# A change to a kernel

A Trainium2 kernel in Tile. Each change is traced through the code before it is run; then its result is given, and at the end why.

## The inputs

From the reference program:

~~~python
D_MODEL = 2048
BATCH = 1
SEQ = 256
DEPTH = 1
MIX_WIDTH = D_MODEL
ATTN_WIDTH = MIX_WIDTH // 2
SSM_WIDTH = MIX_WIDTH - ATTN_WIDTH
HEAD_DIM = 64
N_Q_HEADS = ATTN_WIDTH // HEAD_DIM
KV_RATIO = 8
N_KV_HEADS = N_Q_HEADS // KV_RATIO
KV_DIM = N_KV_HEADS * HEAD_DIM
WINDOW = 128
SSM_GROUP = 16
N_SSM_GROUPS = SSM_WIDTH // SSM_GROUP
STATE = 64
IN_COLS = ATTN_WIDTH + 2 * KV_DIM + SSM_WIDTH
D_FF = ((8 * D_MODEL // 3 + 255) // 256) * 256
CONV_WIDTH = 3
EPS = 1e-6
NEG = -1e30
kernel_name = "hybrid_swa_s5_convffn_sandwich_adaln"
_drawn_inputs = setup_inputs
def setup_inputs(seed: int = 0) -> dict:
    key = jax.random.key(seed)
    ks = jax.random.split(key, 32)
    nrm = jax.random.normal
    G, P, H = N_SSM_GROUPS, STATE, SSM_GROUP
    return {
        "x": nrm(ks[0], (BATCH, SEQ, D_MODEL), jnp.float32),
        "c": nrm(ks[1], (BATCH, D_MODEL), jnp.float32),
        "w_ada": nrm(ks[2], (DEPTH, D_MODEL, 6 * D_MODEL), jnp.float32) * (0.5 * D_MODEL ** -0.5),
        "b_ada": nrm(ks[3], (DEPTH, 6 * D_MODEL), jnp.float32) * 0.02,
        "g_pre_mix": 1.0 + 0.1 * nrm(ks[4], (DEPTH, D_MODEL), jnp.float32),
        "g_post_mix": 1.0 + 0.1 * nrm(ks[5], (DEPTH, D_MODEL), jnp.float32),
        "w_in": nrm(ks[6], (DEPTH, D_MODEL, IN_COLS), jnp.float32) * D_MODEL ** -0.5,
        "attn_sinks": nrm(ks[7], (DEPTH, N_Q_HEADS), jnp.float32),
        "lam_re": -0.5 + 0.01 * nrm(ks[8], (DEPTH, G, P), jnp.float32),
        "lam_im": jnp.pi * jnp.arange(P, dtype=jnp.float32)[None, None, :]
                  + 0.01 * nrm(ks[9], (DEPTH, G, P), jnp.float32),
        "log_step": jax.random.uniform(ks[10], (DEPTH, G), jnp.float32,
                                       minval=math.log(1e-3), maxval=math.log(1e-1)),
        "ssm_b_re": nrm(ks[11], (DEPTH, G, P, H), jnp.float32) * (2 * H) ** -0.5,
        "ssm_b_im": nrm(ks[12], (DEPTH, G, P, H), jnp.float32) * (2 * H) ** -0.5,
        "ssm_c_re": nrm(ks[13], (DEPTH, G, H, P), jnp.float32) * 0.5,
        "ssm_c_im": nrm(ks[14], (DEPTH, G, H, P), jnp.float32) * 0.5,
        "ssm_d": nrm(ks[15], (DEPTH, G, H), jnp.float32),
        "w_glu": nrm(ks[16], (DEPTH, SSM_WIDTH, SSM_WIDTH), jnp.float32) * SSM_WIDTH ** -0.5,
        "g_attn_out": 1.0 + 0.1 * nrm(ks[17], (DEPTH, ATTN_WIDTH), jnp.float32),
        "g_ssm_out": 1.0 + 0.1 * nrm(ks[18], (DEPTH, SSM_WIDTH), jnp.float32),
        "w_out": nrm(ks[19], (DEPTH, MIX_WIDTH, D_MODEL), jnp.float32) * MIX_WIDTH ** -0.5,
        "g_pre_ffn": 1.0 + 0.1 * nrm(ks[20], (DEPTH, D_MODEL), jnp.float32),
        "g_post_ffn": 1.0 + 0.1 * nrm(ks[21], (DEPTH, D_MODEL), jnp.float32),
        "w_up": nrm(ks[22], (DEPTH, D_MODEL, 2 * D_FF), jnp.float32) * D_MODEL ** -0.5,
        "conv_w": nrm(ks[23], (DEPTH, CONV_WIDTH, 2 * D_FF), jnp.float32) * CONV_WIDTH ** -0.5,
        "conv_b": nrm(ks[24], (DEPTH, 2 * D_FF), jnp.float32) * 0.01,
        "w_down": nrm(ks[25], (DEPTH, D_FF, D_MODEL), jnp.float32) * D_FF ** -0.5,
    }
def setup_inputs(seed=0):
    import zlib
    import numpy as np
    out = dict(_drawn_inputs(seed))
    spreads = {}
    factors = {'attn_sinks': 3.227, 'lam_re': 8.0, 'conv_b': 7.389}
    for name, (base, spread) in spreads.items():
        noise = np.random.default_rng([zlib.crc32(name.encode()), seed]).standard_normal(out[name].shape)
        drawn = base * np.exp(spread * noise) if base else spread * noise
        out[name] = __import__('jax').numpy.asarray(drawn.astype(out[name].dtype))
    for name, factor in factors.items():
        out[name] = (out[name] * factor).astype(out[name].dtype)
    return out
~~~

## The kernel

This version passes the check below. Parts that the changes do not touch are left out, as marked.

~~~python
import math
from contextlib import ExitStack
import concourse.bass as bass
import concourse.tile as tile
from concourse import mybir
from concourse._compat import with_exitstack
F32 = mybir.dt.float32
F32R = mybir.dt.float32r
AF = mybir.ActivationFunctionType
ALU = mybir.AluOpType
AX = mybir.AxisListType
PSUM = bass.MemoryType.PSUM
DRAM = bass.MemoryType.DRAM
P = 128
D = 2048
KD = D // P
S = 256
FF = 5632
KF = FF // P
HD = 64
T = 8
NC = S // T
NQ = 32
SH = 16
EPS = 1e-6
NEG = -1e30
LATE = 11
DV = (2, 3)
MAGIC = 12582912.0
TWO_PI = 2.0 * math.pi
TP1 = 6.28125
TP2 = 0.0019350051879882812
TP3 = TWO_PI - TP1 - TP2
SH_M, SC_M, GT_M, SH_F, SC_F, GT_F = range(6)
W_AT = (2, 3, 4, 5, 6, 7, 8, 9)
Z_AT = (10, 11, 12, 13, 14, 15)
ON_PE = {(v, m) for v, n in ((SH_M, KD), (GT_M, 10), (SH_F, KD)) for m in range(n)} | {(SC_M, m) for m in (0, 1, 10, 11)}
C1 = {}
_off = 0
for _n, _w in (("cT", 16), ("ident", 128), ("bT", 96), ("g_pre_mix", 16), ("g_pre_ffn", 16), ("g_post_mix", 16), ("g_post_ffn", 16),
               ("g_attn", 8), ("g_ssm", 8), ("sinks", 16), ("lam_re", 32), ("lam_im", 32), ("log_step", 32)):
    C1[_n] = (_off, _w)
    _off += _w
C1W = _off
C1A = C1["lam_re"][0]
def dap(ap, offset, dims):
    return bass.AP(tensor=ap.tensor, offset=ap.offset + offset, ap=[list(d) for d in dims])
@with_exitstack
def decoder_layer(ctx: ExitStack, tc: tile.TileContext, i, out):
    nc = tc.nc
    ctx.enter_context(tc.manual_schedule(engines={mybir.EngineType.SP}))
    V, A, G, PE = nc.vector, nc.scalar, nc.gpsimd, nc.tensor
    class in_order:
        def __init__(self, e):
            self.e, self.last = e, None
        def __getattr__(self, name):
            def call(*args, **kw):
                self.last = self.no_earlier(getattr(self.e, name)(*args, **kw))
                return self.last
            return call
        def no_earlier(self, ins):
            if self.last is not None:
                tc.add_manual_dep(ins.ins, self.last.ins.name, mybir.DependencyInfo(
                    mybir.DependencyClass.NoSync, mybir.DependencyReason.DATA), reason="order")
            return ins
    const = ctx.enter_context(tc.tile_pool(name="const", bufs=1, reuse_waits="tile"))
    rawp = ctx.enter_context(tc.tile_pool(name="rawp", bufs=6, reuse_waits="tile"))
    keep = ctx.enter_context(tc.tile_pool(name="keep", bufs=1, reuse_waits="tile"))
    dram = ctx.enter_context(tc.tile_pool(name="dram", bufs=1, space=DRAM))
    psum = ctx.enter_context(tc.tile_pool(name="psum", bufs=1, space=PSUM))
    def bank(b, name):
        return psum.tile([P, 512], F32, tag=f"b{b}", name=name)
    cnt = [0]
    def raw(src, cols, name, q=None):
        cnt[0] += 1
        t = rawp.tile([P, 2048], F32, tag="raw", name=f"{name}_{cnt[0]}")
        (q or nc.sync).dma_start(t[:, :cols], src)
        return t
    c1 = const.tile([P, C1A], F32, name="c1")
    nc.sync.dma_start(c1, i["consts"][:, :C1A])
    def col(name):
        o_, w_ = C1[name]
        return c1[:, o_:o_ + w_]
    ident = col("ident")
    def ld_x(name, tt):
        t = keep.tile([P, D], F32, tag=f"x{tt}", name=f"{name}{tt}")
        nc.sync.dma_start(t, i["x"][:, tt])
        return t
    x0 = [ld_x("x0", tt) for tt in range(2)]
    stat = const.tile([P, 64], F32, name="stat")
    neg_half = const.tile([P, 2], F32, name="neg_half")
    V.memset(neg_half, -0.5)
    ones = const.tile([P, 32], F32, name="ones")
    V.memset(ones, 1.0)
    sel = const.tile([P, 1], F32, name="sel")
    V.reduce_sum(sel, ident[:, ::32], axis=AX.X)
    csil = const.tile([P, KD], F32, name="csil")
    A.activation(csil, col("cT"), AF.Exp, scale=-1.0)
    V.tensor_scalar_add(csil, csil, 1.0)
    V.reciprocal(csil, csil)
    V.tensor_mul(csil, csil, col("cT"))
    s0 = ExitStack()
    s0.enter_context(tc.manual_schedule(engines={mybir.EngineType.Pool}))
    after = []
    ada = const.tile([P, 6 * KD], F32, name="ada")
    def ada_granule(vec, m, cbc):
        return ada_sum(vec, m, raw(i["w_ada"][vec, m], 2048, f"ada{vec}"), cbc)
    def ada_sum(vec, m, t, cbc):
        dst = ada[:, vec * KD + m:vec * KD + m + 1]
        return nc.vector.tensor_tensor_reduce(t, t, cbc, 1.0, 0.0, ALU.mult, ALU.add, accum_out=dst)
    bp1 = const.tile([P, 6 * KD], F32, name="bp1")
    V.tensor_scalar_add(bp1, col("bT"), 1.0)
    shift = const.tile([P, 2, KD], F32, name="shift")
    scale = const.tile([P, 2, KD], F32, name="scale")
    def ada_mm(ts, ps):
        for v, t in enumerate(ts):
            for kc in range(KD):
                j = kc % 4
                PE.matmul(ps[32 * j:32 * j + 32, v * P:(v + 1) * P], lhsT=csil[:, kc:kc + 1].to_broadcast([P, 32]),
                          rhs=t[:, kc * P:(kc + 1) * P], start=(kc < 4), stop=(kc >= KD - 4), tile_position=(0, 32 * j),
                          skip_group_check=True)
    def ada_cols(part, n, dst):
        for v in range(n):
            PE.matmul(dst[:, v:v + 1], lhsT=part[:, v * P:(v + 1) * P], rhs=sel, start=True, stop=True, skip_group_check=True)
    def rstd_of(dst, sums, width, n):
        V.tensor_scalar(dst, sums, 1.0 / n, EPS, ALU.mult, ALU.add)
        G.tensor_tensor(dst, dst, neg_half[:, :width], ALU.pow)
    def act_scale(dst, src, s_):
        A.activation(dst, src, AF.Copy, scale=s_)
    act = ctx.enter_context(tc.tile_pool(name="act", bufs=1, reuse_waits="tile"))
    s1 = ExitStack()
    s1p = ExitStack()
    p1 = s1.enter_context(tc.tile_pool(name="p1", bufs=1, reuse_waits="tile"))
    p2b = s1.enter_context(tc.tile_pool(name="p2b", bufs=1, reuse_waits="tile"))
    p2 = s1p.enter_context(tc.tile_pool(name="p2", bufs=1, reuse_waits="tile", side="right"))
    hT = [act.tile([P, 8, S], F32, tag=f"A{j}", name=f"hT{j}") for j in range(2)]
    cdiag = p1.tile([P, D], F32, tag="WM", name="cdiag")
# ... lines 138 to 144 left out
    xsq = p1.tile([P, 2, D], F32, tag="Z0", name="xsq")
    czd = p2.tile([P, 2048], F32, tag="X", name="czd")
# ... lines 147 to 149 left out
    t1 = p1.tile([P, 4096], F32, tag="Z1", name="t1")
    t1o = [0]
    def tmp1(*dims):
        n = math.prod(dims)
        t = t1[:, t1o[0]:t1o[0] + n]
        t1o[0] += n
        if len(dims) > 1:
            names = "abcd"[:len(dims)]
            t = t.rearrange(f"p ({' '.join(names)}) -> p {' '.join(names)}", **dict(zip(names, dims)))
        return t
# ... lines 160 to 172 left out
    def norm_rows(dst, r, ps):
        for tt in range(2):
            diag = xsq[:, 0, tt * P:(tt + 1) * P]
            V.tensor_scalar_mul(diag, ident, r[:, tt:tt + 1])
            PE.matmul(ps[:, tt * P:(tt + 1) * P], lhsT=ones[:, :1].to_broadcast([P, P]), rhs=diag, start=True, stop=True)
        A.copy(dst, ps[:, :S])
    norm_rows(rbc, stat[:, 2:4], bank(6, "ps_rn"))
    kdz = keep.tile([P, D], F32, tag="x0", name="kdz")
    cbc = [keep.tile([P, D], F32, tag="x1", name="cbc")]
    KZ = (T - 1) * SH * T
    md = dram.tile([T, SH, 8, P * T], F32, name="md")
    scA, shA, winA = {}, {}, {}
    def ld_ada(k):
        scA[k] = raw(i["w_ada"][SC_M, k], 2048, "scm")
        shA[k] = raw(i["w_ada"][SH_M, k], 2048, "shm")
    def ld_win(k):
        winA[k] = raw(i["w_in_a"][k], 1792, "win")
# ... lines 190 to 200 left out
    pwt = const.tile([P, 3, NQ, T + 1], F32, tag="pw", name="pwt")
    pw = [pwt[:, r] for r in range(3)]
    bb = p1.tile([P, 2, NQ, SH], F32, tag="bb", name="bb")
    QN = 4
    def cmul(dst, p_re, p_im, m_re, m_im, op, tmp, e=V):
        e.tensor_mul(dst, p_re, m_re)
        e.tensor_mul(tmp, p_im, m_im)
        e.tensor_tensor(dst, dst, tmp, op)
    def bp(t):
        return t.unsqueeze(3).to_broadcast([P, QN, T, SH])
    def bm(t):
        return t.unsqueeze(2).to_broadcast([P, QN, T, SH])
    W = p1.tile([P, NQ, 2, P], F32, tag="WM", name="W")
    tmp = tmp1(QN, T, SH)
    wts = {}
    def w_chunk(qc, e=G):
        qs = slice(qc * QN, (qc + 1) * QN)
        wt = wts[qc] = act.tile([P, 2, QN, T, SH], F32, tag=f"B{qc % 2}", name=f"wt{qc}")
        rr_, ri_ = pw[0][:, qs, 1:], pw[1][:, qs, 1:]
        br_, bi_ = bb[:, 0, qs], bb[:, 1, qs]
        cmul(wt[:, 0], bp(rr_), bp(ri_), bm(br_), bm(bi_), ALU.subtract, tmp, e)
        cmul(wt[:, 1], bp(rr_), bp(ri_), bm(bi_), bm(br_), ALU.add, tmp, e)
    def w_turn(qc, q2):
        wt = wts[qc]
        ps = bank(7, "ps_wt")
        for qq in range(2):
            for r in range(2):
                PE.transpose(ps[:, (qq * 2 + r) * P:(qq * 2 + r + 1) * P],
                             wt[:, r, q2 * 2 + qq].rearrange("p a b -> p (a b)"), ident)
        q = qc * QN + q2 * 2
        A.copy(W[:, q:q + 2].rearrange("p a b c -> p (a b c)"), ps)
    bd = p2b.tile([P, 2, NQ, 2 * SH], F32, tag="V", name="bd")
    G.memset(bd, 0.0)
    dd = p2.tile([P, 2, 3 * P], F32, tag="s", name="dd", bufs=2)[:, 0, :P].rearrange("p (a b) -> p a b", a=T)
    G.dma_start(dd, i["d_diag"])
    mask = p2.tile([P, 2 * P], F32, name="mask")
    G.dma_start(mask, i["mask"])
    c_in = czd[:, 0:1024].rearrange("p (a b c) -> p a b c", a=2, b=NQ)
    ld_win(1)
    nc.sync.dma_start(c_in, i["ssm_c"])
    Z = []
    def z_chunk(qc, e, ztmp):
        if qc == 0:
            Z.extend(p1.tile([P, NQ, T, SH], F32, tag=f"Z{r}", name=f"Z{r}") for r in range(2))
        qs = slice(qc * QN, (qc + 1) * QN)
        pr, pi, pn = (pw[r][:, qs, :T] for r in range(3))
        cr_, ci_ = c_in[:, 0, qs], c_in[:, 1, qs]
        cmul(Z[0][:, qs], bp(pr), bp(pi), bm(cr_), bm(ci_), ALU.subtract, ztmp, e)
        cmul(Z[1][:, qs], bp(pn), bp(pr), bm(cr_), bm(ci_), ALU.subtract, ztmp, e)
    Z_AT_G = (10, 11)
    accA = [bank(b, f"accA{b}") for b in range(7)]
    wb = {}
    def ld_winb(k4):
        wb[k4] = raw(i["w_in_b"][k4], 2048, "winb")
    def proj_a(k, cts):
        hk = hT[k // 8][:, k % 8]
        for ct in cts:
            PE.matmul(accA[ct // 2][:, (ct % 2) * S:(ct % 2 + 1) * S], lhsT=winA[k][:, ct * P:(ct + 1) * P], rhs=hk,
                      start=(k == 0 and ct % 2 == 0), stop=(k == KD - 1), skip_group_check=True)
    late_ada = [(v, m) for v in (GT_M, SC_F) for m in range(KD) if (v, m) not in ON_PE]
    late_pairs = [(GT_M, m) for m in range(KD) if (GT_M, m) in ON_PE]
    ada_in, pair_in = [], []
    def ld(n=1):
        for vec, m in late_ada[:n]:
            ada_in.append((vec, m, raw(i["w_ada"][vec, m], 2048, f"ada{vec}")))
        del late_ada[:n]
    def ldp():
        vec, m = late_pairs.pop(0)
        pair_in.append((vec, m, raw(i["w_ada"][vec, m], 2048, f"ada{vec}")))
    scn = keep.tile([P, D], F32, tag="cbc", name="scn")
    a8 = [scn[:, r * 512:(r + 1) * 512].rearrange("p (q r i) -> p q r i", q=NQ, r=2) for r in range(2)]
    adap = {}
    loads = "d d w d d w d w w d p p d p p d p p d p p d p p d g d g d g d g d".split()
    def pump(n=1):
        for what in loads[:n]:
            {"w": lambda: ld_winb(len(wb)), "p": ldp, "d": ld, "g": ld_glu}[what]()
        del loads[:n]
    wg_ = []
    def ld_glu():
        wg_.append(raw(i["w_glu"][len(wg_)], 2048, "wglu"))
    def ada_part(n):
        ps = bank(7, "ps_ada")
        sc, sh = scA.pop(n), shA.pop(n)
        if (SC_M, n) in ON_PE:
            ts = [sh, sc]
        else:
            ts = [sh]
            ada_sum(SC_M, n, sc, cbc[0])
        ada_mm(ts, ps)
        w = len(ts) * P
        part = p2.tile([P, 3 * P], F32, tag="pT", name="part", bufs=2)[:, :w]
        with tc.high_priority():
            A.copy(part, ps[:, :w])
        adap[n] = ps, part, len(ts)
    def h_col(n):
        ps, part, nt = adap.pop(n)
        res = ps[:, 2 * P:2 * P + nt]
        ada_cols(part, nt, res)
        with tc.high_priority():
            hk = hT[n // 8][:, n % 8]
            sc = res[:, 1:2] if nt > 1 else ada[:, SC_M * KD + n:SC_M * KD + n + 1]
            V.tensor_scalar(scale[:, 0, n:n + 1], sc, bp1[:, SC_M * KD + n:SC_M * KD + n + 1],
                            col("g_pre_mix")[:, n:n + 1], ALU.add, ALU.mult)
            V.tensor_add(shift[:, 0, n:n + 1], res[:, 0:1], col("bT")[:, SH_M * KD + n:SH_M * KD + n + 1])
            V.scalar_tensor_tensor(hk, hk, scale[:, 0, n:n + 1], rbc, ALU.mult, ALU.mult)
            A.activation(hk, hk, AF.Identity, bias=shift[:, 0, n:n + 1])
    def powers():
        V.tensor_mul(ang, li, dt)
        V.tensor_scalar(nn, ang, 1.0 / TWO_PI, MAGIC, ALU.mult, ALU.add)
        V.tensor_scalar_add(nn, nn, -MAGIC)
        V.scalar_tensor_tensor(rr, nn, -TP1, ang, ALU.mult, ALU.add)
        V.scalar_tensor_tensor(rr, nn, -TP2, rr, ALU.mult, ALU.add)
# ... lines 313 to 315 left out
        half_pi = const.tile([P, 1], F32, name="half_pi")
# ... lines 317 to 354 left out
    def b_half(n):
        qs = slice(n * NQ // 2, (n + 1) * NQ // 2)
        frb = fr[:, qs].unsqueeze(2).to_broadcast([P, NQ // 2, SH])
        fib = fi[:, qs].unsqueeze(2).to_broadcast([P, NQ // 2, SH])
        cmul(bb[:, 0, qs], b_re[:, qs], b_im[:, qs], frb, fib, ALU.subtract, btmp)
        cmul(bb[:, 1, qs], b_im[:, qs], b_re[:, qs], frb, fib, ALU.add, btmp)
    with tc.manual_schedule(engines={mybir.EngineType.PE}):
        sv = ExitStack()
        sv.enter_context(tc.manual_schedule(engines={mybir.EngineType.DVE, mybir.EngineType.Activation, mybir.EngineType.Pool}))
        for k in range(-1, KD):
            n = k + 1
            turn = W_AT.index(k) if k in W_AT else None
            if 1 < n < KD:
                ld_ada(n)
# ... lines 369 to 374 left out
            if k >= 0:
                proj_a(k, range(3 if k == 0 else 0, 5))
            if n < KD:
                h_col(n)
            if k == -1:
# ... lines 380 to 382 left out
                b_factor()
            elif k == 0:
                b_half(0)
                proj_a(k, range(5, 8))
            if k > 0:
                proj_a(k, range(5, 8))
                if turn is not None:
                    w_turn(turn, 0)
                proj_a(k, range(8, 11))
                if turn is not None:
                    w_turn(turn, 1)
                proj_a(k, range(11, 14))
# ... lines 395 to 416 left out
            if n == W_AT[-1] + 1:
                for g2 in range(2):
                    A.copy(bd[g2 * HD:(g2 + 1) * HD, :, :, g2 * SH:(g2 + 1) * SH], bb[g2 * HD:(g2 + 1) * HD])
                kd = p1.tile([P, P, T], F32, tag="bb", name="kd")
# ... lines 421 to 423 left out
            if n in Z_AT_G:
                if n == Z_AT_G[0]:
                    ztmpg = act.tile([P, QN, T, SH], F32, tag="B0", name="ztmpg")
# ... lines 427 to 430 left out
    def to_row(src):
        cnt[0] += 1
        row = dram.tile(list(src.shape), F32, name=f"row_{cnt[0]}")
        nc.gpsimd.dma_start(row, src)
        return row
    def row_bcast(row, dst):
        nc.gpsimd.dma_start(dst, dap(row, 0, [[0, P], [1, D]]))
        return dst
    c_row = to_row(cbc[0][:1, :])
    def split(hi, lo, src, e="av"):
        (A.copy if e[0] == "a" else V.tensor_copy)(hi, src)
        (V if e[1] == "v" else G).tensor_sub(lo, src, hi.bitcast(F32))
    def proj_held(acc, held, tt, n):
        tk = slice(tt * P, (tt + 1) * P)
        half, n2 = n // 2, n % 2
        for _, kk, nk, hi, lo, wh, wl, of in held:
            if of == half:
                for a_, b_, last in ((hi, wh, False), (hi, wl, False), (lo, wh, True)):
                    PE.matmul(acc[tt * 4 + n], lhsT=a_[:, tk], rhs=b_[:, n2 * 512:(n2 + 1) * 512],
                              start=False, stop=(kk == nk - 1 and last))
    def proj_tokens(acc, kk, nk, hi, lo, wh, wl, half, tts=(0, 1)):
        for tt in tts:
            tk = slice(tt * P, (tt + 1) * P)
            for a_, b_, first, last in ((hi, wh, True, False), (hi, wl, False, False), (lo, wh, False, True)):
                for n2 in range(2):
                    PE.matmul(acc[tt * 4 + half * 2 + n2], lhsT=a_[:, tk], rhs=b_[:, n2 * 512:(n2 + 1) * 512],
                              start=(kk == 0 and first), stop=(kk == nk - 1 and last))
    s1m = ExitStack()
    s1m.enter_context(tc.manual_schedule(engines={mybir.EngineType.PE}))
    free = V, A, G
    V, A, G = (in_order(e) for e in free)
    after.extend((V, A, G))
    def do(n=1):
        after[0].no_earlier(ada_sum(*ada_in.pop(0), cbc[0]))
        pump(n)
    parts = const.tile([P, 3, 2 * P], F32, tag="pw", name="parts")
    pairs, npair = [], [0]
    def pair():
        (vec, m, t0), (_, _, t1) = pair_in.pop(0), pair_in.pop(0)
        ps = bank(7, "ps_ada")
        ada_mm((t0, t1), ps)
        pump(2)
        part = parts[:, npair[0] % 3]
        npair[0] += 1
        A.copy(part, ps[:, :2 * P])
        pairs.append((ps[:, 2 * P:2 * P + 2], part, vec * KD + m))
    def cols():
        res, part, o = pairs.pop(0)
        ada_cols(part, 2, res)
        V.tensor_copy(ada[:, o:o + 2], res)
    accB = []
    def mm_winb(k4, kk):
        if k4 + kk == 0:
            accB.extend(bank(b, f"accB{b}") for b in (5, 6))
        wt = wb[k4]
        k = 4 * k4 + kk
        for ct in range(4):
            PE.matmul(accB[ct // 2][:, (ct % 2) * S:(ct % 2 + 1) * S], lhsT=wt[:, kk * 512 + ct * P:kk * 512 + (ct + 1) * P],
                      rhs=hT[k // 8][:, k % 8], start=(k == 0 and ct % 2 == 0), stop=(k == KD - 1), skip_group_check=True)
    uT = act.tile([P, 2, T, 4, NC], F32, tag="B0", name="uT")
    ud = dram.tile([2, T, SH, 8, 4 * NC], F32, name="ud")
    U = act.tile([P, 2, 8, 4, NC], F32, tag="B1", name="U")
    for b in range(4):
        m4 = 2 * b % 4
        (A.copy if b % 2 == 0 else V.tensor_copy)(
            uT[:, b // 2, ::-1, m4:m4 + 2].rearrange("p j m c -> p m j c"), accA[b].rearrange("p (m c j) -> p m j c", m=2, j=T))
        if b % 2:
            nc.sync.dma_start(ud[b // 2].rearrange("j h g x -> (h g) j x"), uT[:, b // 2].rearrange("p j m c -> p j (m c)"))
    def u_of(g):
        return U[:, g // 32, g % 8, g // 8 % 4]
    kT = p2.tile([P, S], F32, name="kT")
    vT = p2.tile([P, 3 * P], F32, tag="pT", name="vT", bufs=2)[:, :S]
    A.copy(kT, accA[4][:, :S])
    A.copy(vT, accA[4][:, S:])
    qT = p2.tile([P, 8, S], F32, tag="X", name="qT")
    def q_tiles(b, e):
        e(qT[:, 2 * b:2 * b + 2].rearrange("p a b -> p (a b)"), (accA[5], accA[6], *accB)[b])
# ... lines 508 to 511 left out
    vtok = p2.tile([P, 2, P], F32, name="vtok")
    def v_tok():
        ps = bank(4, "ps_vt")
        for tt in range(2):
            PE.transpose(ps[:, tt * P:(tt + 1) * P], vT[:, tt * P:(tt + 1) * P], ident)
        A.copy(vtok.rearrange("p a b -> p (a b)"), ps[:, :2 * P])
# ... lines 518 to 536 left out
    def vt(vb):
        return W[:, vb * 8:vb * 8 + 2].rearrange("p a b c -> p (a b) c")
    def v_bank(vb):
        ps = bank((2, 3, 4, 7)[vb], "ps_v")
        for b4 in range(4):
            for q4 in range(4):
                q, g2 = vb * 8 + (b4 // 2) * 4 + q4, b4 % 2
                PE.matmul(ps[32 * q4:32 * q4 + 32, b4 * P:(b4 + 1) * P], lhsT=u_of(2 * q + g2),
                          rhs=W[:, q, :, g2 * HD:(g2 + 1) * HD], start=True, stop=True, tile_position=(0, 32 * q4),
                          skip_group_check=True)
        V.tensor_copy(vt(vb).rearrange("p (q r) (g s) -> p q r g s", q=2, g=2),
                      ps.rearrange("p (q g r s) -> p q r g s", q=2, g=2, r=2))
    def v_turn(vb):
        if vb == 0:
            Vs.append(p2b.tile([P, NQ, 2, NC], F32, tag="V", name="Vs"))
        ps = bank((2, 3, 4, 7)[vb], "ps_vtr")
        for q2 in range(2):
            for r in range(2):
                PE.transpose(ps[:, (r * 2 + q2) * P:(r * 2 + q2 + 1) * P], vt(vb)[:, q2 * 2 + r], ident)
        A.copy(Vs[0][:, vb * 8:vb * 8 + 8].rearrange("p q r c -> p r q c"), ps.rearrange("p (r q c) -> p r q c", r=2, q=8))
    NB, NI = 4, NC // 4
    st1, st2 = (scn[:, 1024 + r * 512:1536 + r * 512].rearrange("p (q r i) -> p q r i", q=NQ, r=2) for r in range(2))
    steps = [0]
    def scan(n):
        XB = Vs[0].rearrange("p q r (b i) -> p q r b i", b=NB)
        for st in range(steps[0], steps[0] + n):
            if st < NI - 1:
# ... lines 564 to 568 left out
                V.tensor_add(XB[:, :, :, :, i_], s1_, s2_)
            else:
                b_ = st - NI + 2
                c_ = XB[:, :, :, b_ - 1, NI - 1:NI]
# ... lines 573 to 578 left out
    CH = NC // 2
    def x2_half(ch):
        if ch == 0:
            X2.extend(act.tile([P, NQ // 2, 2, 2, NC], F32, tag=t, name=f"X2{t}") for t in ("A0", "B0"))
            for half in range(2):
                G.memset(X2[half], 0.0)
        c0 = max(ch * CH, 1)
        for half in range(2):
            for g2 in range(2):
                rows = slice(g2 * HD, (g2 + 1) * HD)
                (V.tensor_copy if ch and g2 else A.copy)(
                    X2[half][rows, :, :, g2, c0:(ch + 1) * CH],
                    Vs[0][rows, half * 16:half * 16 + 16, :, c0 - 1:(ch + 1) * CH - 1])
    M = []
    def toeplitz():
        M.append(p1.tile([P, 8, P, 8], F32, tag="WM", name="M"))
        for g in range(0, 8, 2):
            nc.sync.dma_start(M[0][:, g:g + 2].rearrange("p g x o -> p (g x o)"),
                              md[:, :, g:g + 2].rearrange("t h g x -> (t h) (g x)"))
    ast = p2.tile([P, 8, 2, 6], F32, name="ast")
    pss, prob, pts = {}, {}, {}
    def att_scores(hp):
        pss[hp] = [bank(((0, 1), (5, 6))[hp > 3 and hp % 2][h2], "ps_s") for h2 in range(2)]
        for qs, ks, os_ in ((slice(0, P), slice(0, P), slice(0, P)), (slice(P, S), slice(0, S), slice(P, 3 * P))):
            for h2 in range(2):
                rows = slice(h2 * HD, (h2 + 1) * HD)
                PE.matmul(pss[hp][h2][:, os_], lhsT=qT[rows, hp, qs], rhs=kT[rows, ks], start=True, stop=True,
                          tile_position=(h2 * HD, 0), skip_group_check=True)
    def att_max(hp):
        if hp > 1 and hp % 3 == 2:
            s_ = prob[hp] = p1.tile([P, 2, 3 * P], F32, tag="bb", name="s_")
        else:
            s_ = prob[hp] = p2.tile([P, 2, 3 * P], F32, tag="s", name="s_", bufs=2)
        st = ast[:, hp]
        for h2 in range(2):
            sink = col("sinks")[:, hp + 8 * h2:hp + 8 * h2 + 1]
            for b, bs in ((0, slice(0, P)), (1, slice(P, 3 * P))):
                V.tensor_tensor_reduce(s_[:, h2, bs], pss[hp][h2][:, bs], mask[:, P - b * P:2 * P], HD ** -0.5, sink, ALU.add, ALU.max,
                                       accum_out=st[:, h2, 4 + b:5 + b])
        V.tensor_scalar_mul(st[:, :, 0:2], st[:, :, 4:6], -1.0)
        for h2 in range(2):
            for b, bs in ((0, slice(0, P)), (1, slice(P, 3 * P))):
                A.activation(s_[:, h2, bs], s_[:, h2, bs], AF.Exp, bias=st[:, h2, b:b + 1], accum_out=st[:, h2, 2 + b:3 + b])
            A.activation(st[:, h2, 4:6], st[:, h2, 0:2], AF.Exp, bias=col("sinks")[:, hp + 8 * h2:hp + 8 * h2 + 1])
    def att_norm(hp):
        st, s_ = ast[:, hp], prob[hp]
        V.tensor_add(st[:, :, 2:4], st[:, :, 2:4], st[:, :, 4:6])
        V.reciprocal(st[:, :, 2:4], st[:, :, 2:4])
        for h2 in range(2):
            for b, bs in ((0, slice(0, P)), (1, slice(P, 3 * P))):
                act_scale(s_[:, h2, bs], s_[:, h2, bs], st[:, h2, 2 + b:3 + b])
    def pv(hp, heads=(0, 1)):
        s_ = prob[hp]
        pT = pts.setdefault(hp, [])
        for h2 in heads:
            psp = bank((4, 3 if hp < 4 else 4 if hp < 6 else 6)[h2], "ps_p")
            for b in range(3):
                PE.transpose(psp[:, b * P:(b + 1) * P], s_[:, h2, b * P:(b + 1) * P], ident)
            pT.append(p2.tile([P, 3 * P], F32, tag="pT", name="pT", bufs=2))
            A.copy(pT[h2], psp[:, :3 * P])
    def att_out(hp):
        pT = pts.pop(hp)
        o = bank(7, "ps_o")
        for tk, kt, pb, first, last in ((slice(0, P), 0, 0, True, True), (slice(P, S), 0, 1, True, False),
                                        (slice(P, S), 1, 2, False, True)):
            for h2 in range(2):
                rows = slice(h2 * HD, (h2 + 1) * HD)
                PE.matmul(o[rows, tk], lhsT=vtok[:, kt, rows], rhs=pT[h2][:, pb * P:(pb + 1) * P], start=first, stop=last,
                          tile_position=(0, h2 * HD), skip_group_check=True)
        A.copy(qT[:, hp], o[:, :S])
    zys = []
    psy = {}
    def y_mu(yb, n4s=range(4)):
        if yb not in psy:
            psy[yb] = bank((2, 3)[yb % 2], "ps_y")
        for n4 in n4s:
            for g4 in range(4):
                g = 4 * (yb * 4 + n4) + g4
                PE.matmul(psy[yb][32 * g4:32 * g4 + 32, n4 * P:(n4 + 1) * P], lhsT=u_of(g), rhs=M[0][:, g % 8, :, g // 8], start=(n4 == 0),
                          stop=False, tile_position=(0, 32 * g4), skip_group_check=True)
    def y_cx(yb, n4s=range(4)):
        if yb == 0 and n4s[0] == 0:
            zys.append(p2b.tile([P, 2, T, 8, SH], F32, tag="V", name="zy"))
# ... lines 662 to 671 left out
    def y_block(yb, n4s=range(4)):
        y_mu(yb, n4s)
        y_cx(yb, n4s)
    def y_out(yb):
        ps = psy.pop(yb)
        n8 = (yb % 2) * 4
        V.tensor_copy(zys[0][:, yb // 2, :, n8:n8 + 4].rearrange("p j n h -> p n j h"),
                      ps.rearrange("p (n j h) -> p n j h", n=4, j=T))
    zTs = []
    def z_part(n):
        if n == 0:
            zTs.append(act.tile([P, 2, 4, NC, T], F32, tag="A1", name="zT"))
        zT = zTs[0]
        ps = bank(n % 2, "ps_z")
        for jj in range(4):
            PE.transpose(ps[:, jj * P:(jj + 1) * P], zys[0][:, n // 2, (n % 2) * 4 + jj].rearrange("p a b -> p (a b)"), ident)
        A.activation(zT[:, n // 2, :, :, (n % 2) * 4:(n % 2) * 4 + 4].rearrange("p a c j -> p (a c) j"),
                     ps.rearrange("p (j m) -> p m j", j=4), AF.Gelu_apprx_tanh)
    third = []
    def att_square(m):
        if m == 0:
            third.append(p2.tile([P, 2, 3 * P], F32, tag="s", name="s_sq", bufs=2).rearrange("p a b -> p (a b)"))
        sq_sum, scr = third[0][:, :S], third[0][:, S:2 * S]
        if m == 0:
            G.tensor_mul(sq_sum, qT[:, m], qT[:, m])
        else:
            G.tensor_mul(scr, qT[:, m], qT[:, m])
            G.tensor_add(sq_sum, sq_sum, scr)
    mh = [None, None]
    ml = [None, None]
    def sum_rows(ps, sq, m=0, first=None, last=None):
        first = m == 0 if first is None else first
        last = m == 7 if last is None else last
        for tt in range(2):
            PE.matmul(ps[:, tt:tt + 1], lhsT=sq[:, tt * P:(tt + 1) * P], rhs=ones[:, :1], start=(first and tt == 0),
                      stop=last, skip_group_check=True)
    def att_highs(m0, m1):
        if m0 == 0:
            mh[0] = [pz.tile([P, S], F32R, tag=f"mh{m}", name="mh0") for m in range(8)]
        for m in range(m0, m1):
            A.activation(mh[0][m], qT[:, m], AF.Copy, scale=col("g_attn")[:, m:m + 1])
    def att_lows(m0, m1):
        if m0 == 0:
            ml[0] = act.tile([P, 8, S], F32R, tag="A0", name="ml0")
        for m in range(m0, m1):
            V.scalar_tensor_tensor(ml[0][:, m], qT[:, m], col("g_attn")[:, m:m + 1], mh[0][m].bitcast(F32), ALU.mult,
                                   ALU.subtract)
    def B(k4, *kks):
        for kk in kks:
            mm_winb(k4, kk)
    do()
    k_half(0)
    do()
    att_scores(0)
    k_half(1)
    att_max(0)
    do(0)
    v_tok()
    B(0, 0, 1)
# ... lines 731 to 733 left out
    att_max(1)
    do(0)
    do(0)
    B(0, 2)
    att_out(0)
# ... lines 739 to 775 left out
    B(3, 2)
    do()
    pv(3)
    B(3, 3)
# ... lines 780 to 790 left out
    y_mu(1)
    do()
    att_max(5)
    y_cx(1)
# ... lines 795 to 799 left out
    cols()
    do()
    pv(4)
    att_max(6)
# ... lines 804 to 811 left out
    cols()
    do()
    y_block(3, (0, 1))
    att_norm(6)
# ... lines 816 to 822 left out
    cols()
    do()
    att_norm(7)
    zf = zTs[0].rearrange("p n m c j -> p (n m) (c j)")
    pair()
    z_part(2)
    cols()
    do()
    z_part(3)
    s1.close()
    s2 = ExitStack()
    hilo = ctx.enter_context(tc.tile_pool(name="hilo", bufs=5, reuse_waits="tile"))
    hilox = s2.enter_context(tc.tile_pool(name="hilox", bufs=3, reuse_waits="tile"))
    pz = s2.enter_context(tc.tile_pool(name="pz", bufs=1, reuse_waits="tile"))
    nhl = [0]
    def hl(src, name, last=False, e="av"):
        nhl[0] += 1
        if nhl[0] == 29:
            both = keep.tile([P, 2, 1024], F32R, tag="cbc", name=f"hl_{name}")
            h, l = both[:, 0], both[:, 1]
        else:
            pool = hilox if not last and (nhl[0] - 1) % 8 > 4 else hilo
            h = pool.tile([P, 1024], F32R, tag="hi", name=f"h_{name}")
            l = pool.tile([P, 1024], F32R, tag="lo", name=f"l_{name}")
        split(h, l, src, e)
        return h, l
    outs_, out_w = [], {}
    def ld_out():
        outs_.append(raw(i["w_out"][len(outs_)], 2048, "wout"))
    def out_hl(n):
        out_w[n // 2, n % 2] = hl(outs_[n // 2][:, (n % 2) * 1024:(n % 2 + 1) * 1024], "wout")
    ssm = act.tile([P, 8, S], F32, tag="B1", name="ssm")
    nrm = const.tile([P, 4, 2], F32, name="nrm")
    psg = {}
    def glu_mm(ct, ks=range(8)):
        if ct not in psg:
            psg[ct] = bank((0, 4, 2, 3)[ct % 4], "ps_g")
        for k in ks:
            PE.matmul(psg[ct][:, :S], lhsT=wg_[ct // 2][:, (ct % 2 * 8 + k) * P:(ct % 2 * 8 + k + 1) * P], rhs=zf[:, k],
                      start=(k == 0), stop=(k == 7))
# ... lines 863 to 871 left out
    for ct in range(8):
        if ct < 6:
            glu_mm(ct + 2)
        sg = pz.tile([P, S], F32, tag="sg", name="sg", bufs=2)
        A.activation(sg, psg.pop(ct)[:, :S], AF.Sigmoid)
        V.tensor_mul(ssm[:, ct], sg, zf[:, ct])
        if ct in (0, 1, 4, 5):
            do()
        for _ in range((0, 2, 0, 1, 1, 2, 0, 0)[ct]):
            ld_out()
        sqs[ct] = pz.tile([P, S], F32, tag="sq0" if ct == 0 else "sq", name="sqs", bufs=1 if ct == 0 else 2)
# ... lines 883 to 893 left out
            V.tensor_scalar_mul(nrm[:, 2], nrm[:, 0], EPS)
        A.activation(sqs[ct], ssm[:, ct], AF.Square)
        if 0 < ct < 7:
            G.tensor_add(sqs[0], sqs[0], sqs[ct])
        for n in ((0,), (1, 2), (3,))[ct - 5] if ct > 4 else ():
            out_hl(n)
    p3 = s2.enter_context(tc.tile_pool(name="p3", bufs=1, reuse_waits="tile"))
    TAIL = 3
    acc = [bank(b, f"mix{b}") for b in range(6)]
    held = []
    def out_proj(k, half):
        wh, wl = out_w.pop((k, half))
        args = (acc, k, KD, mh[k // 8][k % 8], ml[k // 8][:, k % 8], wh, wl, half)
        if k < KD - TAIL:
            proj_tokens(*args)
        else:
            held.append(args)
    out_proj(0, 0)
    out_hl(4)
    sum_rows(psq, sqs[0], 0, True, False)
    out_proj(1, 0)
    out_hl(5)
    sum_rows(psq, sqs[7], 7)
    V.tensor_scalar(nrm[:, 3], psq[:, :2], 1.0 / 1024, EPS, ALU.mult, ALU.add)
    V.tensor_mul(nrm[:, 3], nrm[:, 3], nrm[:, 1])
    G.tensor_tensor(nrm[:, 3], nrm[:, 3], neg_half, ALU.pow)
    diags = []
    for tt in range(2):
        diags.append(p3.tile([P, P], F32, tag="diag", name="diag", bufs=2))
        V.tensor_scalar_mul(diags[tt], ident, nrm[:, 3, tt:tt + 1])
    out_proj(2, 0)
    ps = bank(6, "r_ssm")
    for tt in range(2):
        PE.matmul(ps[:, tt * P:(tt + 1) * P], lhsT=ones[:, :1].to_broadcast([P, P]), rhs=diags[tt], start=True, stop=True)
    r_ssm = p3.tile([P, S], F32, name="r_ssm")
    A.copy(r_ssm, ps[:, :S])
    acc.extend(bank(b, f"mix{b}") for b in (6, 7))
    for k in range(3):
        out_proj(k, 1)
        out_hl(6 + k)
    mh[1] = []
    ml[1] = p3.tile([P, 8, S], F32R, tag="zh", name="ml1")
    def ssm_half(m):
        for mm in (m, m + 1):
            V.scalar_tensor_tensor(ssm[:, mm], ssm[:, mm], col("g_ssm")[:, mm:mm + 1], r_ssm, ALU.mult, ALU.mult)
            mh[1].append(pz.tile([P, S], F32R, tag=f"mh{mm}", name="mh1"))
            split(mh[1][mm], ml[1][:, mm], ssm[:, mm])
    G1 = None
    nw = 9
    for k in range(3, KD):
        while len(outs_) < min(k + 3, KD):
            ld_out()
            ld()
        while nw < min(2 * k + 6, 2 * KD):
            out_hl(nw)
            nw += 1
        out_proj(k, 0)
        out_proj(k, 1)
        if 3 < k < 8:
            ssm_half(2 * k - 8)
        if ada_in:
            do()
        if k == 9:
            x1 = [ld_x("x1", 0)]
        elif k == 13:
            wu0, wu1 = (raw(i["w_up"][0, vg], 2048, "wup") for vg in range(2))
            x1.append(ld_x("x1", 1))
        if G1 is None:
            g1c = p3.tile([P, KD], F32, name="g1c")
            V.tensor_add(g1c, ada[:, GT_M * KD:(GT_M + 1) * KD], bp1[:, GT_M * KD:(GT_M + 1) * KD])
            V.tensor_mul(g1c, g1c, col("g_post_mix"))
            G1 = []
        elif G1 is not None and len(G1) == 0 and k > 6:
            G1 = [dram.tile([P, KD], F32, name="g1_row")]
            nc.sync.dma_start(G1[0], g1c)
        elif G1 is not None and len(G1) == 1:
            G1.append(p3.tile([P, D], F32, name="G1"))
            nc.sync.dma_start(G1[1], dap(G1[0], 0, [[0, P], [1, D]]))
    G1 = G1[1]
    ld(len(late_ada))
    while ada_in:
        do()
    V.tensor_add(scale[:, 1], ada[:, SC_F * KD:(SC_F + 1) * KD], bp1[:, SC_F * KD:(SC_F + 1) * KD])
    V.tensor_mul(scale[:, 1], scale[:, 1], col("g_pre_ffn"))
    def hl_half(wu, half):
        return hl(wu[:, half * 1024:(half + 1) * 1024], "wup", True)
    def hl_up(f, vg):
        wu = raw(i["w_up"][f, vg], 2048, "wup")
        return [hl_half(wu, half) for half in range(2)]
    ups = [[hl_half(wu0, 0), hl_half(wu0, 1)], [hl_half(wu1, 0)]]
    def square_bank(pool, tt, n, acc, o):
        junk = pool.tile([P, 512], F32, tag="junk", name="junk", bufs=1)
        A.activation(junk, acc[tt * 4 + n], AF.Square, accum_out=stat[:, o + n:o + n + 1])
    def gain_bank(tt, n, acc, Gr, prod):
        V.tensor_mul(prod[:, n * 512:(n + 1) * 512], acc[tt * 4 + n], Gr[:, n * 512:(n + 1) * 512])
    def rstd_start(o, eps):
        V.reduce_sum(stat[:, o + 4:o + 5], stat[:, o:o + 3], axis=AX.X)
        V.tensor_scalar(stat[:, o + 4:o + 5], stat[:, o + 4:o + 5], 1.0 / D, eps, ALU.mult, ALU.add)
    def rstd_end(o):
        V.tensor_scalar(stat[:, o + 5:o + 6], stat[:, o + 3:o + 4], 1.0 / D, stat[:, o + 4:o + 5], ALU.mult, ALU.add)
        G.tensor_tensor(stat[:, o + 5:o + 6], stat[:, o + 5:o + 6], neg_half[:, :1], ALU.pow)
    def add_bank(tt, n, prod, dst, o):
        sl = slice(n * 512, (n + 1) * 512)
        V.scalar_tensor_tensor(dst[tt][:, sl], prod[:, sl], stat[:, o + 5:o + 6], x1[tt][:, sl], ALU.mult, ALU.add)
    def finish_rows(pool, tt, acc, Gr, dst, o, eps, store):
        cnt[0] += 1
        prod = rawp.tile([P, D], F32, tag="raw", name=f"prod_{cnt[0]}")
        for n in range(4):
            square_bank(pool, tt, n, acc, o)
            if n == 3:
                rstd_start(o, eps)
                rstd_end(o)
            gain_bank(tt, n, acc, Gr, prod)
        for n in range(4):
            if n < DV[tt]:
                add_bank(tt, n, prod, dst, o)
            else:
                sl = slice(n * 512, (n + 1) * 512)
                A.activation(prod[:, sl], prod[:, sl], AF.Copy, scale=stat[:, o + 5:o + 6])
                G.tensor_add(dst[tt][:, sl], prod[:, sl], x1[tt][:, sl])
            nc.sync.dma_start(store[tt * P:(tt + 1) * P, n * 512:(n + 1) * 512], dst[tt][:, n * 512:(n + 1) * 512])
    h2 = [act.tile([P, 4, 2, S], F32R, tag=t, name=f"h2{t}") for t in ("A1", "A0", "B0", "B1")]
    def h2_of(m):
        return h2[m // 4][:, m % 4, 0], h2[m // 4][:, m % 4, 1]
    prods = [rawp.tile([P, D], F32, tag="raw", name=f"prod{tt}") for tt in range(2)]
    psx = {}
    def x_turn(tt, n):
        psx[tt, n] = bank(tt * 4 + n, "ps_x2")
        for kk in range(4):
            k = n * 4 + kk
            PE.transpose(psx[tt, n][:, kk * P:(kk + 1) * P], x1[tt][:, k * P:(k + 1) * P], ident)
    def x_scale(tt, n):
        V.tensor_mul(prods[tt][:, n * 512:(n + 1) * 512].rearrange("p (a b) -> p a b", a=4),
                     psx[tt, n].rearrange("p (a b) -> p a b", a=4),
                     scale[:, 1, n * 4:n * 4 + 4].unsqueeze(2).to_broadcast([P, 4, P]))
    def x_split(tt, n, e):
        tk = slice(tt * P, (tt + 1) * P)
        split(h2[n][:, :, 0, tk], h2[n][:, :, 1, tk],
              prods[tt][:, n * 512:(n + 1) * 512].rearrange("p (a b) -> p a b", a=4), e)
    def up_half(ps, parts, tt, halves=(0, 1)):
        tk = slice(tt * P, (tt + 1) * P)
        pv2 = ps.rearrange("p (a b) -> p a b", a=2)
        for half in halves:
            wh, wl = parts[half]
            for k in range(8):
                kk, ks = half * 8 + k, slice(k * P, (k + 1) * P)
                PE.matmul(pv2[:, :, tk], lhsT=wh[:, ks], rhs=h2[kk // 4][:, kk % 4, :, tk], start=(tt == 0 and kk == 0),
                          stop=(kk == KD - 1), skip_group_check=True)
                PE.matmul(ps[:, tk], lhsT=wl[:, ks], rhs=h2_of(kk)[0][:, tk], start=False, stop=(kk == KD - 1),
                          skip_group_check=True)
    def up_mm(f, vg, parts):
        ps = bank((2 * f + vg) % 6, "ps_u")
        for half in range(2):
            wh, wl = parts[half]
            for k in range(8):
                kk, ks = half * 8 + k, slice(k * P, (k + 1) * P)
                PE.matmul(ps, lhsT=wh[:, ks], rhs=h2[kk // 4][:, kk % 4].rearrange("p a b -> p (a b)"), start=(kk == 0),
                          stop=(kk == KD - 1), skip_group_check=True)
                PE.matmul(ps[:, :S], lhsT=wl[:, ks], rhs=h2_of(kk)[0], start=False, stop=(kk == KD - 1), skip_group_check=True)
        return ps
    def sq(tt, n):
        square_bank(p3, tt, n, acc, 8 + 16 * tt)
    def gain(tt, n):
        gain_bank(tt, n, acc, G1, prods[tt])
    def x_add(tt, n):
        add_bank(tt, n, prods[tt], x1, 8 + 16 * tt)
# ... lines 1060 to 1120 left out
    for tt in range(2):
        for n in range(4):
            junk = p3.tile([P, 512], F32, tag="junk", name="junk", bufs=1)
# ... lines 1124 to 1129 left out
    for tt in range(2):
        diag = p3.tile([P, P], F32, tag="diag", name="diag", bufs=2)
# ... lines 1132 to 1134 left out
    p4 = ctx.enter_context(tc.tile_pool(name="p4", bufs=1, reuse_waits="tile"))
    rbc = p4.tile([P, S], F32, name="rbc")
    A.copy(rbc, ps[:, :S])
    s1m.close()
    V, A, G = free
    ffa = p4.tile([P, KF, S], F32, name="ffa")
    cw = p4.tile([P, 2, KF, 4], F32, name="cw")
    G.dma_start(cw, i["conv"])
    csum = p4.tile([P, 2, LATE, 3], F32, name="csum")
    rlate = p4.tile([P, 2, LATE], F32, name="rlate")
    blate = p4.tile([P, 2, LATE, 3], F32, name="blate")
# ... lines 1146 to 1148 left out
    def up_tile(f, vg, y):
        n_ = 2 * f + vg + 2
        if 3 < n_ < 2 * KF:
            ups.append(hl_up(n_ // 2, n_ % 2))
        ps = early.pop(0) if early else up_mm(f, vg, ups.pop(0))
        u = p4.tile([P, S], F32, tag=f"y{vg}", name="u", bufs=3)
        A.copy(u, ps[:, S:])
# ... lines 1156 to 1158 left out
        w_ = cw[:, vg, f]
        A.activation(y, u[:, :S], AF.Identity, scale=w_[:, 2:3], bias=w_[:, 3:4])
        V.scalar_tensor_tensor(y[:, 1:], u[:, :S - 1], w_[:, 1:2], y[:, 1:], ALU.mult, ALU.add)
        V.scalar_tensor_tensor(y[:, 2:], u[:, :S - 2], w_[:, 0:1], y[:, 2:], ALU.mult, ALU.add)
    def norm_h2(m):
        t = ffa[:, LATE + m]
        h, l = h2_of(m)
        V.tensor_add(t, h.bitcast(F32), l.bitcast(F32))
        V.tensor_mul(t, t, rbc)
    def shift_pair(m):
        ps = bank(7, "ps_ada")
        ada_mm([raw(i["w_ada"][SH_F, m + v], 2048, "ada") for v in range(2)], ps)
        part = parts[:, m // 2 % 3]
        A.copy(part, ps[:, :2 * P])
        return part, ps[:, 2 * P:2 * P + 2], m
    def shift_cols(part, res, m):
        ada_cols(part, 2, res)
        o = SH_F * KD + m
        V.tensor_add(shift[:, 1, m:m + 2], res, col("bT")[:, o:o + 2])
    def add_shift():
        for m in range(KD):
            h, l = h2_of(m)
            t, s_ = ffa[:, LATE + m], shift[:, 1, m:m + 1]
            A.activation(h, t, AF.Identity, bias=s_)
            V.scalar_tensor_tensor(l, t, s_, h.bitcast(F32), ALU.add, ALU.subtract)
    def late_sum(n):
        f, vg = LATE - 1 - n // 2, n % 2
        t = raw(i["w_up_t"][f, vg], 2048, "wupt")
        V.tensor_tensor_reduce(t, t, shbc[0], 1.0, 0.0, ALU.mult, ALU.add, accum_out=rlate[:, vg, f:f + 1])
        V.tensor_scalar_mul(blate[:, vg, f], csum[:, vg, f], rlate[:, vg, f:f + 1])
        y = ffa[:, KF - 1 - f if vg else f]
        V.tensor_add(y[:, :2], y[:, :2], blate[:, vg, f, :2])
        A.activation(y[:, 2:], y[:, 2:], AF.Identity, bias=blate[:, vg, f, 2:3])
        if vg:
            A.activation(y, y, AF.Gelu_apprx_tanh)
            V.tensor_mul(ffa[:, f], y, ffa[:, f])
    shbc = []
    for f in range(KF):
        if f == LATE:
            add_shift()
        for vg in range(2):
            n = 2 * f + vg
            if f < LATE:
                up_tile(f, vg, ffa[:, KF - 1 - f if vg else f])
            else:
                y = p4.tile([P, S], F32, tag=f"y{vg}", name=f"y{vg}", bufs=3)
                up_tile(f, vg, y)
                if vg == 0:
                    yv = y
            if n < 2 * LATE:
                if 1 < n < 2 + KD:
                    norm_h2(n - 2)
                if n % 2 == 0 and n < KD:
                    shp = shift_pair(n)
                elif n < KD:
                    shift_cols(*shp)
                    if n == KD - 1:
                        ps = bank(6, "ps_row")
                        PE.matmul(ps[:KD, :P], lhsT=shift[:, 1], rhs=ident, start=True, stop=True)
                        shr = p4.tile([KD, P], F32, name="shr")
                        A.copy(shr, ps[:KD, :P])
                        shbc.append(row_bcast(to_row(shr), keep.tile([P, D], F32, tag="cbc", name="shbc")))
            elif f < KF - LATE:
                for j in range((n - 2 * LATE) * 2 * LATE // (2 * KF - 4 * LATE),
                               (n + 1 - 2 * LATE) * 2 * LATE // (2 * KF - 4 * LATE)):
                    late_sum(j)
        if f >= LATE:
            A.activation(y, y, AF.Gelu_apprx_tanh)
            V.tensor_mul(ffa[:, f], y, yv)
    g2c = p4.tile([P, KD], F32, name="g2c")
    acc = [bank(b, f"dn{b}") for b in range(8)]
    held = []
    for f in range(KF):
        wd = raw(i["w_down"][f], 2048, "wdn")
        if f == 4:
            cbc2 = row_bcast(c_row, act.tile([P, D], F32, tag="A1", name="cbc2"))
        if f > 4 and f % 2 and f // 2 - 2 < KD:
            ada_granule(GT_F, f // 2 - 2, cbc2)
        if f == 2 * KD + 4:
            V.tensor_add(g2c, ada[:, GT_F * KD:], bp1[:, GT_F * KD:])
            V.tensor_mul(g2c, g2c, col("g_post_ffn"))
            G2 = row_bcast(to_row(g2c), act.tile([P, D], F32, tag="A0", name="G2"))
        fh = p4.tile([P, S], F32R, tag="y0", name="fh", bufs=3)
        fl = p4.tile([P, S], F32R, tag="y1", name="fl", bufs=3)
        split(fh, fl, ffa[:, f])
        for half in range(2):
            wh, wl = hl(wd[:, half * 1024:(half + 1) * 1024], "wdn", True)
            args = (acc, f, KF, fh, fl, wh, wl, half)
            if f < KF - 2:
                proj_tokens(*args)
            else:
                held.append(args)
    for tt in range(2):
        for n in range(4):
            proj_held(acc, held, tt, n)
    for tt in range(2):
        finish_rows(p4, tt, acc, G2, x1, 48 + 8 * tt, EPS, out)
def _layout(x, c, w_ada, b_ada, g_pre_mix, g_post_mix, w_in, attn_sinks, lam_re, lam_im, log_step, ssm_b_re, ssm_b_im,
            ssm_c_re, ssm_c_im, ssm_d, w_glu, g_attn_out, g_ssm_out, w_out, g_pre_ffn, g_post_ffn, w_up, conv_w, conv_b,
            w_down):
    import numpy as np
    a = {}
    f32 = np.float32
    def cols(v):
        return v.reshape(-1, P).T
    def rows(v):
        return v.reshape(P, KD)
    def state(v):
        return v.reshape(NQ, 2, HD).transpose(1, 2, 0).reshape(P, NQ)
# ... lines 1268 to 1272 left out
    parts = {
        "cT": c[0].reshape(P, KD), "ident": np.eye(P, dtype=f32),
        "bT": np.concatenate([(rows if v in (GT_M, GT_F) else cols)(b_ada[0][v * D:(v + 1) * D]) for v in range(6)], axis=1),
        "g_pre_mix": cols(g_pre_mix[0]),
        "g_pre_ffn": cols(g_pre_ffn[0]), "g_post_mix": rows(g_post_mix[0]), "g_post_ffn": rows(g_post_ffn[0]), "g_attn": cols(g_attn_out[0][pair]),
# ... lines 1278 to 1284 left out
    for v in range(6):
        for m in range(KD):
            w = w_ada[0][:, v * D:(v + 1) * D]
            w = (w[:, m::KD] if v in (GT_M, GT_F) else w[:, m * P:(m + 1) * P]).reshape(P, KD, P)
            ga.append((w if (v, m) in ON_PE else w.transpose(2, 1, 0)).reshape(P, D))
    a["w_ada"] = np.array(ga).reshape(6, KD, P, D)
    w = w_in[0]
# ... lines 1292 to 1294 left out
    def state4(v):
        return v.reshape(NQ, 2, HD, SH).transpose(1, 2, 0, 3).reshape(P, 1, NQ, SH)
# ... lines 1297 to 1315 left out
def kernel(**inputs):
# ... lines 1317 to 1321 left out
    for name, a in _layout(**{k: np.asarray(v) for k, v in inputs.items()}).items():
        arrays[f"in_{name}_dram"] = a
        args[name] = nc.dram_tensor(f"in_{name}_dram", a.shape, mybir.dt.from_np(a.dtype), kind="ExternalInput").ap()
    out = nc.dram_tensor("out_0_dram", (S, D), F32, kind="ExternalOutput").ap()
# ... lines 1326 to 1330 left out
~~~

## The check

Each version is built for the chip and then run in the instruction-level simulator with its race detector on. The run must end, and the outputs must be finite and agree with the reference within bounds. A version can fail by a data race, a semaphore race, a deadlock, NaN or inf, wrong values, a read of memory that it has not written, or a refusal by the build. The simulator fills memory that was never written with NaN and refuses most reads of bytes that still belong to an earlier tile. Tile gives a tile its slot at its first write; tiles of one tag take their slots in the order in which the code first writes them, while other ready work may be reordered; a deadlock over slots is found when the kernel is built.

## Change 1, to the kernel above

~~~diff
--- before.py
+++ after.py
@@ -34,7 +34,8 @@
 SH_M, SC_M, GT_M, SH_F, SC_F, GT_F = range(6)
 W_AT = (2, 3, 4, 5, 6, 7, 8, 9)
 Z_AT = (10, 11, 12, 13, 14, 15)
-ON_PE = {(v, m) for v, n in ((SH_M, KD), (GT_M, 10), (SH_F, KD)) for m in range(n)} | {(SC_M, m) for m in (0, 1, 10, 11)}
+NSH = 4
+ON_PE = {(v, m) for v, n in ((SH_M, 0), (GT_M, 0), (SH_F, NSH)) for m in range(n, 10 if v == GT_M else KD)} | {(SC_M, m) for m in (0, 1, 10, 11)}
 C1 = {}
 _off = 0
 for _n, _w in (("cT", 16), ("ident", 128), ("bT", 96), ("g_pre_mix", 16), ("g_pre_ffn", 16), ("g_post_mix", 16), ("g_post_ffn", 16),
@@ -257,7 +258,7 @@
         for ct in cts:
             PE.matmul(accA[ct // 2][:, (ct % 2) * S:(ct % 2 + 1) * S], lhsT=winA[k][:, ct * P:(ct + 1) * P], rhs=hk,
                       start=(k == 0 and ct % 2 == 0), stop=(k == KD - 1), skip_group_check=True)
-    late_ada = [(v, m) for v in (GT_M, SC_F) for m in range(KD) if (v, m) not in ON_PE]
+    late_ada = [(v, m) for v in (GT_M, SC_F, SH_F) for m in range(KD) if (v, m) not in ON_PE]
     late_pairs = [(GT_M, m) for m in range(KD) if (GT_M, m) in ON_PE]
     ada_in, pair_in = [], []
     def ld(n=1):
@@ -973,6 +974,7 @@
     ld(len(late_ada))
     while ada_in:
         do()
+    V.tensor_add(shift[:, 1, :NSH], ada[:, SH_F * KD:SH_F * KD + NSH], col("bT")[:, SH_F * KD:SH_F * KD + NSH])
     V.tensor_add(scale[:, 1], ada[:, SC_F * KD:(SC_F + 1) * KD], bp1[:, SC_F * KD:(SC_F + 1) * KD])
     V.tensor_mul(scale[:, 1], scale[:, 1], col("g_pre_ffn"))
     def hl_half(wu, half):
@@ -1208,11 +1210,11 @@
             if n < 2 * LATE:
                 if 1 < n < 2 + KD:
                     norm_h2(n - 2)
-                if n % 2 == 0 and n < KD:
-                    shp = shift_pair(n)
-                elif n < KD:
+                if n % 2 == 0 and n < KD - NSH:
+                    shp = shift_pair(NSH + n)
+                elif n < KD - NSH:
                     shift_cols(*shp)
-                    if n == KD - 1:
+                    if n == KD - NSH - 1:
                         ps = bank(6, "ps_row")
                         PE.matmul(ps[:KD, :P], lhsT=shift[:, 1], rhs=ident, start=True, stop=True)
                         shr = p4.tile([KD, P], F32, name="shr")
~~~

### Trace

1. Diff, in order.
 - `NSH`/`ON_PE`: alters which `w_ada` granules go through PE and which layout `_layout` gives them.
 - `late_ada`: gains `(SH_F, m)` for m not in `ON_PE`, loaded to `rawp` tag "raw" and summed on DVE with `cbc[0]` (`keep` tag "x1").
 - New `V.tensor_add` after `while ada_in`: writes `shift[:, 1, :4]` from `ada` and `bT`.
 - Up-projection loop: `shift_pair(NSH + n)`, bounds `KD - NSH`, row matmul at n = 11; uses bank 7, `parts`, bank 6.

2. `ON_PE` by hand. SH_M: `range(0, 16)`. GT_M: `range(0, 10)`. SH_F: `range(4, 16)`. The SC_M four are unchanged. Only SH_F 0..3 leave the set, as meant. `late_pairs` keeps its ten GT_M entries, so the ten "p" tokens still match.

3. Is the layout of SH_F 0..3 right for a DVE sum? `_layout` takes `w[:, m*P:(m+1)*P]` reshaped to (p, kd, column); outside `ON_PE` it is transposed to (column, kd, p). That is the treatment SC_F gets. `ada_sum` writes `ada[:, SH_F*KD + m]`, one value per output column on its partition. `bT` for SH_F uses `cols`, also one column per partition. The sum therefore has the same form as what `shift_cols` makes. Values agree.

4. The new add reads `ada` columns 48..51, each written by one `ada_sum` before `while ada_in` ends, and `bT` in SBUF; shapes are [128,4] on all three. `shift[:, 1, :4]` is disjoint from what `shift_cols` writes, columns 4..15. All operands are legal DVE fp32 SBUF operands. The DVE read-after-write needs a wait, which Tile generates.

5. Up loop. n = 0: `shift_pair(4)`, part index 4//2%3 = 2. n = 1: columns 4,5. n = 6: `shift_pair(10)`, index 2. n = 10: `shift_pair(14)`, index 1. n = 11: columns 14,15, then the bank 6 matmul reads all of `shift[:, 1]`, every column written. n = 12..15: nothing on shift. `norm_h2` runs n = 2..17 unaltered. `add_shift` at f = 11 comes later. `row_bcast` is issued once, earlier than before, well ahead of `late_sum`. No gap here.

6. `late_ada` length. Before: GT_M 10..15 = 6, SC_F = 16, total 22. After: 26, the four SH_F last. Where are the 26 loads issued? The `loads` string holds 6 "d" in its first ten tokens (d d w d d w d w w d), 5 in the five "p p d" groups, 4 in the "g d" groups: 15. Its first six tokens, d d w d d w, fill exactly the six `rawp` slots, which fits a prefill through `pump` in left-out lines. A direct `ld` in a left-out line would alter the count; none is printed.

7. The output-projection loop gives the rest: `while len(outs_) < min(k + 3, KD): ld_out(); ld()`. The ct loop calls `ld_out` 0+2+0+1+1+2+0+0 = 7 times. k = 3 needs 6 and k = 4 needs 7: no call. k = 5 needs 8: one call. Then one each for k = 6..13, where min(16,16) = 16. That is 9 `ld()` calls.
 Before: 15 + 9 = 24 ≥ 22, so the last granule was loaded at k = 11 and `ld(len(late_ada))` loaded none.
 After: 26 − 24 = 2. SH_F 2 and 3 are loaded only by `ld(len(late_ada))`, after the loop.

8. What lies between? At k = 13: `x1.append(ld_x("x1", 1))`. `ld_x` makes `keep.tile(... tag=f"x{tt}")`, tag "x1", in a pool with bufs=1, and fills it by `nc.sync.dma_start`. `cbc = [keep.tile([P, D], F32, tag="x1", name="cbc")]` has that same slot. So the new x1 tile's first write must wait for the release of `cbc`, and a release depends on all accessors of the tile, including ones written later in the code.

9. Who accesses `cbc[0]` after k = 13? Each `do()` runs `ada_sum(*ada_in.pop(0), cbc[0])`. Before the change, any left-over `do()` read raw tiles whose DMA was issued on SP ahead of the x1 load; these could finish, and x1 then followed. With 26, the `ada_sum` of SH_F 2 and SH_F 3 reads `cbc[0]` and two raw tiles whose DMAs are written after the x1 load.

10. Can SP issue those two loads first? `ctx.enter_context(tc.manual_schedule(engines={mybir.EngineType.SP}))` covers the whole kernel, so SP keeps code order, and every load involved is on `nc.sync`. The Trainium skill's DMA page says a semaphore wait is held on the issuing sequencer before dispatch, so a blocked x1 load also holds back what follows it on SP.
 The cycle: x1 load (SP) waits for `cbc` release → waits for `ada_sum` of SH_F 2, 3 (DVE) → waits for their raw loads (SP) → stand behind the x1 load (SP).

11. Does something break it? `cbc` is a list, so a left-out line might rebind `cbc[0]`; that is not visible. The printed `c_row` and `cbc2` serve only GT_F, in the down projection. The placement of the x1[1] load at k = 13, against k = 9 for x1[0], two trips after the old last `ld`, fits the slot being held by `cbc` up to there. Reordering DVE does not help, as the missing data are behind SP.

12. Raw slots after k = 13: `wu0` and `wu1` are read only by `hl_half` after the `do()`s, so two of six are held, leaving four for two granules. That is not a further block, and space grows by nothing.

13. Weighing: values, layout, `shift` coverage and operands all close. The count in steps 6 and 7 leaves two granule loads behind the load that takes over `cbc`'s slot, which is a cycle on every schedule since SP is in code order. The open points are a direct `ld` or a rebinding of `cbc[0]` in left-out lines. The forecast is a slot deadlock found when the kernel is built.

Verdict before the run: it deadlocks (chance of passing: 14 in 100).

### Result

The version deadlocked.

~~~text
DeadlockException: Deadlock detected!
Tile x11_3158 (needed by I-3159, InstDMACopy from kernel.py::88) is waiting for a slot of tag 'x1' of pool 'keep' (bufs=1); all of that tag's slots are held by cbc_188.
If the tiles on a line above must be live at the same time, raise bufs= for their tag or give some of them another tag.
  line 1328, in kernel: with tile.TileContext(nc, schedule_with_timeline_sim=True) as tc:
~~~

## Trying a fix

Step 10 found it: x11_3158 is the tile of `ld_x("x1", 1)`, and cbc_188 holds the one slot of tag 'x1' for two sums whose loads follow on SP. A repair must put every remaining late load before that copy; `k == 13` needs no recount.

~~~diff
--- before.py
+++ after.py
@@ -958,4 +958,5 @@
             x1 = [ld_x("x1", 0)]
         elif k == 13:
+            ld(len(late_ada))
             wu0, wu1 = (raw(i["w_up"][0, vg], 2048, "wup") for vg in range(2))
             x1.append(ld_x("x1", 1))
@@ -972,5 +973,4 @@
             nc.sync.dma_start(G1[1], dap(G1[0], 0, [[0, P], [1, D]]))
     G1 = G1[1]
-    ld(len(late_ada))
     while ada_in:
         do()
~~~

All 26 granule loads now stand ahead of the x1 copy on SP, so the remaining `do()` calls can finish and release `cbc`. The risk is raw space: two late granules plus `wu0` and `wu1` need four of six slots, beside any granules likely still queued; those drain without a later SP load. No tile grows. A second fault, hidden in the earlier row broadcast, remains possible but is less likely than a pass. Chance of passing: 85 in 100.

The patched version passed the check.

The patched version passed, though not run on a chip. The patch cures the fault: the last load precedes the x1 copy, and the change stays whole.

False: "two sums whose loads follow" is one, and "four of six slots" is three. "A repair must" goes too far: `x1.append(ld_x("x1", 1))` could move behind the drain instead. "granules likely still queued" rests on left-out lines.

## Why change 1 failed

A slot of a bufs=1 tag is freed only after every accessor of its tile; that is Tile's rule. The code keeps SP in order, so a load that feeds one of those accessors cannot stand behind the copy that takes over the slot.

Before the change the count protected these lines: 15 granules through the "d" tokens and one each at k = 4..10 made all 22. With 26, k = 13 reaches 25, and only `(SH_F, 3)` was left.

On a chip. The build stops while the instructions are being ordered, so no program exists and nothing reaches a chip.

The trace in hindsight. The trace's forecast was right. Steps 8 to 10 decided it, though the count was off.

Step 7 is false: "= 7 times" is 6. "k = 4 needs 7: no call" should be one call. "9 `ld()` calls" is 10. "15 + 9 = 24" is 15 + 10 = 25. "loaded at k = 11" is k = 10. "26 − 24 = 2" is 26 − 25 = 1, so "SH_F 2 and 3" is SH_F 3 alone. Step 9's "SH_F 2 and SH_F 3", "two raw tiles" and "those two loads" in step 10, step 10's "SH_F 2, 3", step 12's "two granules" and step 13's "two granule loads" should all be one. Step 11's "two trips after" is three.

The doubt about rebinding `cbc[0]` is settled by `cbc_188`. Step 6's prefill and the absence of an unseen `ld` rested on left-out lines.

To carry over. When entries are added to a load list drained in fixed numbers, count the loads issued before the next tile of a bufs=1 tag takes over the slot their consumers read. On a queue kept in code order, even one load left behind that takeover closes a cycle.
